# Normalised S5 and mLSTM block with product-key routed expert layer

A Trainium2 kernel in raw Bass, and a series of changes to it. Each change is traced through the code, then its result is given.

The kernel normalises the input, runs an S5 state-space branch and four mLSTM heads, merges them into a residual and adds a product-key expert layer. The sync queue streams weight units into the two slots of `raw`; the scalar engine makes the high part and the vector engine (in the query loop, GpSimd) the remainder, so that `mm3` forms each product from three matmuls. Projections alternate between the two PSUM banks of `mm`, with `proj_done` counting finished projections and `proj_free` counting emptied banks. Each engine runs its own program, and semaphores attached to the producing instructions order buffers between engines. Chains on one vector queue are ordered too, by step counts such as `pk_step`.

## The inputs

The reference program's inputs, by name, type and shape:

~~~text
x: float32 [1, 512, 2048]
norm1_g: float32 [1, 2048]
w_in: float32 [1, 2048, 7688]
lam_re: float32 [1, 32, 64]
lam_im: float32 [1, 32, 64]
log_dt: float32 [1, 32]
b_re: float32 [1, 32, 64, 16]
b_im: float32 [1, 32, 64, 16]
c_re: float32 [1, 32, 16, 64]
c_im: float32 [1, 32, 16, 64]
d_skip: float32 [1, 512]
w_glu: float32 [1, 512, 4096]
conv_w: float32 [1, 4, 1536]
conv_b: float32 [1, 1536]
w_q: float32 [1, 4, 384, 384]
w_k: float32 [1, 4, 384, 384]
w_v: float32 [1, 4, 384, 384]
b_i: float32 [1, 4]
b_f: float32 [1, 4]
mh_gain: float32 [1, 1536]
mlstm_skip: float32 [1, 1536]
w_mlstm_out: float32 [1, 1536, 2048]
w_out: float32 [1, 2048, 2048]
norm2_g: float32 [1, 2048]
w_query: float32 [1, 2048, 2048]
key1: float32 [1, 8, 128, 128]
key2: float32 [1, 8, 128, 128]
expert_u: float32 [1, 16384, 2048]
expert_v: float32 [1, 16384, 2048]
norm_f_g: float32 [2048]
~~~

## The kernel

This version passes the check below. Parts that the changes do not touch are left out, as marked.

~~~python
from contextlib import ExitStack
import numpy as np
import concourse.bass as bass
from concourse import mybir
ALU = mybir.AluOpType
ACT = mybir.ActivationFunctionType
AX_X = mybir.AxisListType.X
F32 = mybir.dt.float32
F32R = mybir.dt.float32r
I32 = mybir.dt.int32
U32 = mybir.dt.uint32
P = 128
T = 512
D = 2048
KC = D // P
SSM_W, ML_W, HEADS, HD = 512, 1536, 4, 384
SC, MC, HC = SSM_W // P, ML_W // P, HD // P
TB = T // P
STATE, GROUP, GROUPS = 64, 16, 32
PH, NKEY, TOPK = 8, 128, 16
EPS = 1e-6
UNIT = 2048
U_SSM, U_XM, U_Z, U_GA, U_GB = 0, 4, 16, 28, 44
U_GLU, U_QKV, U_YB, U_WO, U_WQ = 60, 68, 76, 92, 108
U_EXP = 124
GROUPS_E = 32
N_STREAM = U_EXP + 8 * GROUPS_E
O_GLU, O_QKV, O_YB, O_WO, O_WQ, O_EXP = 60, 92, 132, 148, 164, 180
V_G1, V_G2, V_GF, V_DSKIP, V_CW, V_CB, V_GAIN, V_SKIP = 0, 16, 32, 48, 52, 100, 112, 124
V_LRE, V_LIM, V_LDT, V_BI, V_BF, N_VEC = 136, 152, 168, 184, 185, 186
LOG2E, LN2_HI, LN2_LO = 1.4426950408889634, 0.693359375, -2.12194440e-4
ROUND = 12582912.0
HALF_PI = (1.5703125, 4.837512969970703125e-4, 7.54978995489188216e-8)
NEG_BIG = -3.0e38
S5_STEPS, ML_STEPS, PK_STEPS = 164, 27, 67
def build(nc, a, out_d):
    ctx = ExitStack()
    with ctx:
        base = (nc.sbuf_base + 63) // 64 * 64
        room = nc.sbuf_usable_end - base
        def S(name, shape, dt, kb):
            size = 4 * int(np.prod(shape[1:]))
            assert kb * 1024 + size <= room, (name, kb * 1024 + size, room)
            return nc.alloc_sbuf_tensor_at(name, shape, dt, offset=base + int(kb * 1024))
        def sem(name):
            return ctx.enter_context(nc.semaphore(name))
# ... lines 47 to 149 left out
        def bank(name):
            return ctx.enter_context(nc.psum_tensor(name, [P, T], F32))
# ... lines 152 to 158 left out
        spill = nc.dram_tensor("spill", (56, P, T), F32).ap()
        ya_d = nc.dram_tensor("ya_d", (KC, P, T), F32).ap()
        gates_d = nc.dram_tensor("gates_d", (3, HEADS, T), F32).ap()
        g_d = nc.dram_tensor("g_d", (16, P, P, 32), F32).ap()
# ... lines 163 to 189 left out
        xr_in = [sem("xr_in0"), sem("xr_in1")]
        key_in, khi_done, klo_done = sem("key_in"), sem("khi_done"), sem("klo_done")
        qhi_done, sco_done, sco_free = sem("qqhi_done"), sem("sco_done"), sem("sco_free")
        gsub_done, gexp_done, eqm_done, slot_done = sem("gsub_done"), sem("gexp_done"), sem("eqm_done"), sem("slot_done")
        eq_done = sem("eq_done")
        tr_done, trc_done = sem("tr_done"), sem("trc_done")
        hot_done, hot_used, gps_free = sem("hot_done"), sem("hot_used"), sem("gps_free")
        gst_out = [sem("gst_out0"), sem("gst_out1")]
        g_in = sem("g_in")
        af_done, acthi_done, actlo_done = sem("af_done"), sem("acthi_done"), sem("actlo_done")
        v_done, v_free = sem("v_done"), sem("v_free")
        fin_done, fin_out = sem("fin_done"), [sem("fin_out0"), sem("fin_out1")]
        dve_step, pool_step = sem("dve_step"), sem("pool_step")
        s5_step, ml_step, pk_step = sem("s5_step"), sem("ml_step"), sem("pk_step")
        waited = sem("waited")
        ms_done, msd_done = sem("ms_done"), sem("msd_done")
        block = ctx.enter_context(nc.Block())
        @block.sync
        def _(sp):
            for i in range(4):
                sp.dma_start(x[:, 4 * i:4 * i + 4, :], a["xT"][:, 4 * i:4 * i + 4, :]).then_inc(x_in[i], 16)
            for k in range(2):
                sp.dma_start(raw[:, k, :], a["stream"][k]).then_inc(raw_in[k], 16)
            with sp.Fori(1, N_STREAM // 2) as m:
                for k in range(2):
                    sp.wait_ge(hi_done, 2 * m + k - 1)
                    sp.wait_ge(lo_done, 2 * m + k - 1)
                    sp.dma_start(raw[:, k, :], a["stream"][2 * m + k]).then_inc(raw_in[k], 16)
        @block.gpsimd
        def _(pool):
            n = [0]
            def step(ins):
                n[0] += 1
                ins.then_inc(pool_step, 1)
                pool.wait_ge(pool_step, n[0])
            pool.dma_start(vec[:], a["vecs"]).then_inc(vec_in, 16)
            pool.memset(ones[:], 1.0).then_inc(const_done, 1)
            pool.dma_start(wif[:], a["wif"]).then_inc(wif_in, 16)
            pool.dma_start(craw[:], a["c_tab"]).then_inc(craw_in, 16)
# ... lines 229 to 231 left out
            pool.affine_select(out=ident[:], in_=ident[:], compare_op=ALU.not_equal, fill=1.0, base=0,
                               pattern=[[-1, P]], channel_multiplier=1).then_inc(const_done, 1)
            pool.affine_select(out=tri[:], in_=tri[:], compare_op=ALU.is_ge, fill=0.0, base=0,
                               pattern=[[1, P]], channel_multiplier=-1).then_inc(const_done, 1)
            pool.iota(iota[:], [[1, P]], base=0, channel_multiplier=0,
                      allow_small_or_imprecise_dtypes=True).then_inc(const_done, 1)
            pool.wait_ge(gates_done, 1)
            pool.dma_start(gates_d.rearrange("g h t -> h g t"), gout[0:HEADS, :, :]).then_inc(gates_out, 16)
            pool.wait_ge(coef_done, 1)
            pool.wait_ge(proj_free, SC)
            with pool.Fori(0, SC) as c:
                pool.wait_ge(cm_done, 4 * c)
# ... lines 244 to 273 left out
            def glu_block(p, b):
                pool.wait_ge(proj_free, O_GLU + 4 * p + 2 * b + 2)
                pool.wait_ge(sa_in[b], 16 * p + 16)
                pool.tensor_tensor(vt[:, b, :], vt[:, b, :], sa[:, b, :], ALU.mult).then_inc(ya_done, 1)
                pool.wait_ge(ya_done, 2 * p + b + 1)
                pool.dma_start(ya_d[2 * p + b], vt[:, b, :]).then_inc(ya_out[b], 16)
# ... lines 280 to 327 left out
            with pool.Fori(1, KC // 2) as p:
                for b in range(2):
                    pool.wait_ge(proj_free, O_WO + 2 * p + b - 1)
                    pool.dma_start(xres[:, b, :], a["xT"][:, 2 * p + b, :]).then_inc(xr_in[b], 16)
            pool.dma_start(key_raw[:], a["keys"]).then_inc(key_in, 16)
# ... lines 333 to 355 left out
            with pool.Fori(2, GROUPS_E) as g:
                pool.wait_ge(g_in, 16 * g)
                pool.wait_ge(af_done, 4 * g - 4)
                pool.dma_start(gg[:, g % 2, :, :], gg_src[g]).then_inc(g_in, 16)
            with pool.Fori(0, KC // 2) as p:
                for b in range(2):
                    pool.wait_ge(fin_done, 2 * p + b + 1)
                    pool.dma_start(out_d[:, 2 * p + b, :], fin[:, b, :]).then_inc(fin_out[b], 16)
            for b in range(2):
                pool.wait_ge(fin_out[b], 16 * 8)
        @block.scalar
        def _(act):
            def met():
                act.wait_ge(const_done, 4)
            def split_hi(m, k, free=None):
                act.wait_ge(raw_in[k], 16 * m + 16)
                if free is not None:
                    act.wait_ge(*free)
                act.activation(whi[:, k, :], raw[:, k, :], ACT.Copy).then_inc(hi_done, 1)
            def next_hi(m, k, free):
                nm, nk = (m, 1) if k == 0 else (m + 1, 0)
                split_hi(nm, nk, free)
            def squares(r, src):
                for d in range(KC):
                    if 16 * r + d >= 2:
                        act.wait_ge(ssq_done, 16 * r + d - 1)
                    if r == 0 and d % 4 == 0:
                        act.wait_ge(x_in[d // 4], 16)
                    act.activation(sq[:, d % 2, :], src[:, d, :], ACT.Square).then_inc(sq_done, 1)
                act.wait_ge(ms_done, r + 1)
                act.activation(rs[:], ms[:], ACT.Sqrt).then_inc(rt_done, 1)
            act.wait_ge(const_done, 4)
            act.activation(ones_r[:], ones[:], ACT.Copy).then_inc(onesr_done, 1)
            squares(0, x)
            split_hi(0, 0)
            with act.Fori(0, KC) as d:
                met()
                act.wait_ge(xn_done, d + 1)
                act.activation(hn_hi[:, d, :], x[:, d, :], ACT.Copy).then_inc(ahi_done, 1)
            for nu in range(SC):
                next_hi(nu // 2, nu % 2, (proj_done, nu))
                act.wait_ge(proj_done, nu + 1)
                act.activation(uT[:, nu, :], mm[nu % 2][:], ACT.Copy).then_inc(proj_free, 1)
            def spilled(m, k, func):
                next_hi(m, k, (proj_done, 2 * m + k))
                act.wait_ge(proj_done, 2 * m + k + 1)
                act.wait_ge(stage_out[k], 16 * (m - U_XM // 2))
                act.activation(stage[:, k, :], mm[k][:], func).then_inc(proj_free, 1)
                act.wait_ge(proj_free, 2 * m + k + 1)
                act.dma_start(spill[2 * m + k - U_XM], stage[:, k, :]).then_inc(stage_out[k], 16)
            with act.Fori(U_XM // 2, U_Z // 2) as m:
# ... lines 407 to 417 left out
            with act.Fori(0, SC) as c:
# ... lines 419 to 421 left out
                    for r in range(2):
                        act.wait_ge(bu_done, 8 * c + 2 * k + r + 1)
                        if r == 0:
                            act.wait_ge(prot_done, 4 * c + k)
                            act.wait_ge(rot_done, 4 * c + k)
                        act.activation(bus[:, r, :], sb_[r][:], ACT.Copy).then_inc(bus_done, 1)
                    spilled(m, 1, ACT.Sigmoid)
                act.wait_ge(yp_done, c + 1)
                act.activation(dtmp[:, 0, :], dtmp[:, 0, :], ACT.Gelu_apprx_tanh).then_inc(yg_done, 1)
                met()
                act.wait_ge(yg_done, c + 1)
                act.activation(y_hi[:, c, :], dtmp[:, 0, :], ACT.Copy).then_inc(yhi_done, 1)
            with act.Fori(0, 4) as q:
                for k in range(2):
                    next_hi(U_GLU // 2 + q, k, (proj_done, O_GLU + 8 * q + 4 * k))
                    for b in range(2):
                        act.wait_ge(proj_done, O_GLU + 8 * q + 4 * k + 2 * b + 2)
                        act.wait_ge(proj_free, O_GLU + 8 * q + 4 * k + 2 * b - 2)
                        act.activation(sgt[:, b, :], mm[1][:], ACT.Sigmoid).then_inc(sg_done, 1)
            with act.Fori(0, HEADS) as h:
                split_hi(U_QKV // 2 + h, 1, (proj_done, O_QKV + 10 * h))
                act.wait_ge(xm_in, 16 * h + 16)
                for c in range(HC):
                    act.activation(xm_hi[:, c, :], xmr[:, c, :], ACT.Copy).then_inc(xmhi_done, 1)
                for c in range(HC):
                    act.wait_ge(cv_done, 3 * h + c + 1)
                    act.wait_ge(hflo_done, 3 * h)
                    if c == 2:
                        act.wait_ge(xclo_done, 3 * h + 1)
                    act.activation(xcf[:, c % 2, :], cv[:, c % 2, :], ACT.Silu).then_inc(silu_done, 1)
                    met()
                    act.wait_ge(silu_done, 3 * h + c + 1)
                    act.activation(xc_hi[:, 3 * h + c, :], xcf[:, c % 2, :], ACT.Copy).then_inc(xchi_done, 1)
                for j in range(10):
                    act.wait_ge(proj_done, O_QKV + 10 * h + j + 1)
                    if j < 3:
                        act.activation(q_hi[:, j, :], mm[j % 2][:], ACT.Copy).then_inc(qkv_hi_done, 1)
                    elif j < 6:
                        act.activation(k_hi[:, j - 3, :], mm[j % 2][:], ACT.Copy, scale=HD ** -0.5)\
                            .then_inc(qkv_hi_done, 1)
                    else:
                        act.activation(v_hi[:, j - 6, :], mm[j % 2][:, 0:HD], ACT.Copy).then_inc(qkv_hi_done, 1)
                split_hi(U_QKV // 2 + h + 1, 0, (proj_done, O_QKV + 10 * h + 10))
                for s in range(TB):
                    w = T - P * s
                    act.wait_ge(en_done, 4 * h + s + 1)
                    act.activation(ex[:, s % 2, 0:w], ex[:, s % 2, 0:w], ACT.Exp).then_inc(ex_done, 1)
                    act.wait_ge(pf_done, 4 * h + s + 1)
                    act.activation(p_hi[:, s, P * s:T], pf[:, s % 2, 0:w], ACT.Copy).then_inc(phi_done, 1)
                for c in range(HC):
                    act.wait_ge(hc_done, 3 * h + c + 1)
                    act.activation(hsq[c], hh[:, c, :], ACT.Square).then_inc(hsq_done, 1)
                act.wait_ge(msd_done, h + 1)
                act.activation(rs[:], cv[:, 0, :], ACT.Sqrt).then_inc(std_done, 1)
                for c in range(HC):
                    met()
                    act.wait_ge(hf_done, 3 * h + c + 1)
                    act.activation(xc_hi[:, 3 * h + c, :], hh[:, c, :], ACT.Copy).then_inc(hfhi_done, 1)
            with act.Fori(0, KC // 2) as p:
                for k in range(2):
                    next_hi(U_YB // 2 + p, k, (proj_done, O_YB + 2 * p + k))
                    met()
                    act.wait_ge(mt_done, 2 * p + k + 1)
                    act.activation(mg_hi[:, 2 * p + k, :], mt[:, k, :], ACT.Copy).then_inc(mghi_done, 1)
            with act.Fori(0, KC // 2) as p:
                for k in range(2):
                    next_hi(U_WO // 2 + p, k, (proj_done, O_WO + 2 * p + k))
            act.wait_ge(proj_free, O_WQ)
            squares(1, h2)
            with act.Fori(0, KC // 2) as p:
                for k in range(2):
                    met()
                    act.wait_ge(xn_done, KC + 2 * p + k + 1)
                    act.activation(t_hi[:, 2 * p + k, :], xt[:, k, :], ACT.Copy).then_inc(ahi_done, 1)
            act.wait_ge(key_in, 16)
            act.activation(key_hi[:], key_raw[:], ACT.Copy).then_inc(khi_done, 1)
            with act.Fori(0, PH) as hd:
                for k in range(2):
                    next_hi(U_WQ // 2 + hd, k, (proj_done, O_WQ + 2 * hd + k))
                    act.wait_ge(proj_done, O_WQ + 2 * hd + k + 1)
                    act.wait_ge(sco_done, 2 * hd)
                    act.activation(qq_hi[:, k, :], mm[k][:], ACT.Copy).then_inc(qhi_done, 1)
                act.wait_ge(gsub_done, hd + 1)
                act.activation(ge[:], ge[:], ACT.Exp).then_inc(gexp_done, 1)
            for v in range(3):
                act.wait_ge(tr_done, v + 1)
                act.activation(slot_t[:, v, :], (dn, pv[0], pv[1])[v][:], ACT.Copy).then_inc(trc_done, 1)
            act.sem_inc(gps_free, 2)
            with act.Fori(0, 8) as r:
                for s in range(2):
                    act.wait_ge(gst_out[s], 16 * r)
                    with act.Fori(0, 2) as q:
                        for b in range(2):
                            for v in range(2):
                                met()
                                act.wait_ge(hot_used, 16 + 64 * r + 32 * s + 16 * q + 8 * b + 4 * v + 4)
                                act.activation(
                                    gst[:, s, :, :].rearrange("p j (q b v t) -> p q b v j t", q=2, b=2, v=2)
                                    [:, q, b, v, :, :],
                                    sb_[v][:].rearrange("p (t j) -> p j t", t=4), ACT.Copy).then_inc(gps_free, 1)
            for jj in range(4):
                next_hi((U_EXP + jj) // 2, jj % 2, (proj_done, O_EXP + jj))
                act.wait_ge(proj_done, O_EXP + jj + 1)
                if jj >= 2:
                    act.wait_ge(af_done, jj - 1)
                act.activation(gl[:, jj % 2, :], mm[jj % 2][:], ACT.Gelu_apprx_tanh).then_inc(proj_free, 1)
                act.wait_ge(af_done, jj + 1)
                act.activation(act_hi[:, 0, jj, :], af[:, jj % 2, :], ACT.Copy).then_inc(acthi_done, 1)
            with act.Fori(0, GROUPS_E - 1) as g:
                for jj in range(4):
                    m = (U_EXP + 4) // 2 + 4 * g + jj
                    if jj == 0:
                        act.wait_ge(proj_done, O_EXP + 4)
                    split_hi(m, 1, (v_done, 16 * g + 4 * jj))
                    act.wait_ge(proj_done, O_EXP + 4 * g + jj + 5)
                    act.wait_ge(af_done, 4 * g + jj + 3)
                    act.activation(gl[:, jj % 2, :], mm[jj % 2][:], ACT.Gelu_apprx_tanh).then_inc(proj_free, 1)
                    split_hi(m + 1, 0, (proj_done, O_EXP + 4 * g + jj + 5))
                    met()
                    if jj == 0:
                        act.wait_ge(v_done, 16 * g)
                    act.wait_ge(af_done, 4 * g + jj + 5)
                    act.activation(act_hi[:, (g + 1) % 2, jj, :], af[:, jj % 2, :], ACT.Copy).then_inc(acthi_done, 1)
            for jj in range(3):
                nu = U_EXP + 4 + 8 * (GROUPS_E - 1) + jj + 1
                split_hi(nu // 2, nu % 2, (v_done, 16 * (GROUPS_E - 1) + 4 * jj))
            act.wait_ge(v_free, 16 * GROUPS_E)
            squares(2, h2)
        @block.vector
        def _(dve):
            n = [0]
            def step(ins):
                n[0] += 1
                ins.then_inc(dve_step, 1)
                dve.wait_ge(dve_step, n[0])
            def stepper(s, at):
                k = [0]
                def one(ins, wait=True, apart=False):
                    k[0] += 1
                    ins.then_inc(s, 1)
                    if wait:
                        dve.wait_ge(s, at + k[0])
                    if apart:
                        carrier()
                return one, k
            def carrier():
                dve.sem_inc(waited, 1)
            def split_lo(m, k):
                dve.wait_ge(hi_done, 2 * m + k + 1)
                dve.tensor_tensor(wlo[:, k, :], raw[:, k, :], whi[:, k, :].bitcast(F32), ALU.subtract)\
                    .then_inc(lo_done, 1)
            def next_lo(m, k):
                nm, nk = (m, 1) if k == 0 else (m + 1, 0)
                split_lo(nm, nk)
            def newton(one, y, ms_, tmp):
                one(dve.tensor_tensor(tmp, y, y, ALU.mult))
                one(dve.tensor_tensor(tmp, tmp, ms_, ALU.mult))
                one(dve.tensor_scalar(tmp, tmp, -0.5, 1.5, ALU.mult, ALU.add))
                one(dve.tensor_tensor(y, y, tmp, ALU.mult))
            def norm_scale(r):
                dve.wait_ge(ssq_done, KC * (r + 1))
                dve.tensor_scalar(ms[:], st[:], 1.0 / D, EPS, ALU.mult, ALU.add).then_inc(ms_done, 1)
                dve.wait_ge(rt_done, r + 1)
                step(dve.reciprocal(rs[:], rs[:]))
                dve.wait_ge(ms_done, r + 1)
                newton(step, rs[:], ms[:], nt[:])
            def cols(v0, nv):
                return vec[:, v0:v0 + nv].rearrange("p (d o) -> p d o", o=1)
            dve.wait_ge(vec_in, 16)
            norm_scale(0)
            def xn(d):
                dve.scalar_tensor_tensor(x[:, d, :], x[:, d, :], cols(V_G1, KC)[:, d, :], rs[:],
                                         ALU.mult, ALU.mult).then_inc(xn_done, 1)
            def xlo(d):
                dve.wait_ge(ahi_done, d + 1)
                dve.tensor_tensor(hn_lo[:, d, :], x[:, d, :], hn_hi[:, d, :].bitcast(F32), ALU.subtract)\
                    .then_inc(alo_done, 1)
            split_lo(0, 0)
            xn(0)
# ... lines 601 to 606 left out
            C = {}
            def col(name):
                if name not in C:
                    C[name] = len(C)
                return cw[:, C[name], :]
            def ts(o, i, s1, s2, o1, o2=None):
                step(dve.tensor_scalar(o, i, s1, s2, o1, o2) if o2 is not None else
                     dve.tensor_scalar(o, i, s1, None, o1))
            def tt(o, i, j, op):
                step(dve.tensor_tensor(o, i, j, op))
            def stt(o, i, s, j, o1, o2):
                step(dve.scalar_tensor_tensor(o, i, s, j, o1, o2))
            radius = col("radius")
            def exp_of(o, i):
                xx, nn, rr, qq = col("xx"), col("nn"), col("rr"), col("qq")
                ts(xx, i, -88.02, 89.0, ALU.max, ALU.min)
                ts(nn, xx, LOG2E, ROUND, ALU.mult, ALU.add)
                ts(nn, nn, -ROUND, None, ALU.add)
                stt(rr, nn, -LN2_HI, xx, ALU.mult, ALU.add)
                stt(rr, nn, -LN2_LO, rr, ALU.mult, ALU.add)
                ts(qq, rr, 1.0 / 5040, None, ALU.mult)
                for c in (1.0 / 720, 1.0 / 120, 1.0 / 24, 1.0 / 6, 0.5, 1.0):
                    stt(qq, qq, c, rr, ALU.add, ALU.mult)
                ts(xx.bitcast(I32), nn, 127.0, 8388608.0, ALU.add, ALU.mult)
                stt(o, qq, 1.0, xx, ALU.add, ALU.mult)
# ... lines 632 to 735 left out
            with dve.Fori(0, SC) as c:
                one, count = stepper(s5_step, S5_STEPS * c)
                dve.wait_ge(chunk_done, c + 1)
                for k in range(4):
# ... lines 740 to 759 left out
                    dve.wait_ge(bus_done, 8 * c + 2 * k + 2)
                    one(dve.tensor_tensor(dtmp[:, 0, :], bus[:, 0, :], tc_, ALU.mult), wait=False)
                    one(dve.tensor_tensor(dtmp[:, 1, :], bus[:, 1, :], ts_, ALU.mult))
                    dve.tensor_tensor(rin[:, 0, :], dtmp[:, 0, :], dtmp[:, 1, :], ALU.add).then_inc(rot_done, 1)
# ... lines 764 to 770 left out
                    dve.wait_ge(scan_done, 8 * c + 2 * k + 2)
                    one(dve.tensor_tensor(dtmp[:, 0, :], wst[:, 0, :], tc_, ALU.mult), wait=False)
                    one(dve.tensor_tensor(dtmp[:, 1, :], wst[:, 1, :], ts_, ALU.mult))
                    dve.wait_ge(cm_done, 4 * c + k)
# ... lines 775 to 782 left out
            with dve.Fori(0, 4) as q:
                for k in range(2):
                    next_lo(U_GLU // 2 + q, k)
                    for b in range(2):
                        f = 4 * q + 2 * k + b
                        dve.wait_ge(sg_done, f + 1)
                        dve.wait_ge(ya_out[b], 16 * (2 * q + k))
                        dve.tensor_tensor(vt[:, b, :], mm[0][:], sgt[:, b, :], ALU.mult).then_inc(proj_free, 2)
            for b in range(2):
                dve.wait_ge(ya_out[b], 16 * 8)
            with dve.Fori(0, HEADS) as h:
# ... lines 794 to 796 left out
                def conv(c):
                    dve.wait_ge(silu_done, 3 * h + 1 if c == 2 else 3 * h)
                    o, i = cv[:, c % 2, :], xmr[:, c, :]
                    tap = [cols(V_CW + MC * j, MC)[:, 3 * h + c, :] for j in range(4)]
                    one(dve.tensor_scalar(o, i, tap[3], cols(V_CB, MC)[:, 3 * h + c, :], ALU.mult, ALU.add))
                    for lag in (1, 2, 3):
                        ins = dve.scalar_tensor_tensor(o[:, lag:T], i[:, 0:T - lag], tap[3 - lag], o[:, lag:T],
                                                       ALU.mult, ALU.add)
                        if lag < 3:
                            one(ins)
                        else:
                            ins.then_inc(cv_done, 1)
                def conv_lo(c):
                    dve.wait_ge(xchi_done, 3 * h + c + 1)
                    dve.tensor_tensor(xc_lo[:, 3 * h + c, :], xcf[:, c % 2, :],
                                      xc_hi[:, 3 * h + c, :].bitcast(F32), ALU.subtract).then_inc(xclo_done, 1)
# ... lines 813 to 818 left out
                for j in range(10):
                    dve.wait_ge(qkv_hi_done, 10 * h + j + 1)
                    src = mm[j % 2]
                    if j < 3:
                        dve.tensor_tensor(q_lo[:, j, :], src[:], q_hi[:, j, :].bitcast(F32), ALU.subtract)\
                            .then_inc(proj_free, 1)
                    elif j < 6:
                        dve.scalar_tensor_tensor(k_lo[:, j - 3, :], src[:], HD ** -0.5,
                                                 k_hi[:, j - 3, :].bitcast(F32), ALU.mult, ALU.subtract)\
                            .then_inc(proj_free, 1)
                    else:
                        dve.tensor_tensor(v_lo[:, j - 6, :], src[:, 0:HD], v_hi[:, j - 6, :].bitcast(F32),
                                          ALU.subtract).then_inc(proj_free, 1)
                split_lo(U_QKV // 2 + h + 1, 0)
                def exponent(s):
                    dve.tensor_scalar(ex[:, s % 2, 0:T - P * s], m_bc[:, P * s:T], gcol[:, s:s + 1], 0.0,
                                      ALU.add, ALU.min).then_inc(en_done, 1)
# ... lines 836 to 865 left out
                for c in range(HC):
                    one(dve.tensor_tensor(hh[:, c, :], hh[:, c, :], rs[:], ALU.mult), wait=False)
                    dve.wait_ge(xs_done, 3 * h + c + 1)
                    one(dve.tensor_scalar(xcf[:, c % 2, :], xcf[:, c % 2, :], cols(V_SKIP, MC)[:, 3 * h + c, :], None,
# ... lines 870 to 877 left out
            with dve.Fori(0, KC // 2) as p:
                for k in range(2):
                    next_lo(U_YB // 2 + p, k)
                    dve.wait_ge(yl_in[k], 32 * p + 32)
                    dve.wait_ge(proj_done, O_YB + 2 * p + k + 1)
                    dve.tensor_tensor(mt[:, k, :], mm[k][:], sbl[:, k, :], ALU.mult).then_inc(proj_free, 1)
                    dve.wait_ge(proj_free, O_YB + 2 * p + k + 1)
                    dve.tensor_tensor(mt[:, k, :], mt[:, k, :], yal[:, k, :], ALU.add).then_inc(mt_done, 1)
                    dve.wait_ge(mghi_done, 2 * p + k + 1)
                    dve.tensor_tensor(mg_lo[:, 2 * p + k, :], mt[:, k, :], mg_hi[:, 2 * p + k, :].bitcast(F32),
                                      ALU.subtract).then_inc(mglo_done, 1)
            with dve.Fori(0, KC // 2) as p:
                for k in range(2):
                    next_lo(U_WO // 2 + p, k)
                    dve.wait_ge(xr_in[k], 16 * p + 16)
                    dve.wait_ge(proj_done, O_WO + 2 * p + k + 1)
                    dve.tensor_tensor(h2[:, 2 * p + k, :], mm[k][:], xres[:, k, :], ALU.add).then_inc(proj_free, 1)
            norm_scale(1)
            def tn(d, k):
                dve.wait_ge(alo_done, KC + d - 1)
                dve.scalar_tensor_tensor(xt[:, k, :], h2[:, d, :], cols(V_G2, KC)[:, d, :], rs[:],
                                         ALU.mult, ALU.mult).then_inc(xn_done, 1)
            def tlo(d, k):
                dve.wait_ge(ahi_done, KC + d + 1)
                dve.tensor_tensor(t_lo[:, d, :], xt[:, k, :], t_hi[:, d, :].bitcast(F32), ALU.subtract)\
                    .then_inc(alo_done, 1)
            tn(0, 0)
            with dve.Fori(0, KC // 2 - 1) as p:
                for k in range(2):
                    tn(2 * p + k + 1, (k + 1) % 2)
                    tlo(2 * p + k, k)
            tn(KC - 1, 1)
            tlo(KC - 2, 0)
            tlo(KC - 1, 1)
            dve.wait_ge(khi_done, 1)
            dve.tensor_tensor(key_lo[:], key_raw[:], key_hi[:].bitcast(F32), ALU.subtract).then_inc(klo_done, 1)
            def top16(one, vals, vo_, io_):
                width = vals.shape[-1]
                one(dve.max(vo_[:, 0:8], vals), apart=True)
                one(dve.max_index(io_[:, 0:8], vo_[:, 0:8], vals), wait=False)
                one(dve.match_replace(tw[:, 0:width], vo_[:, 0:8], vals, NEG_BIG), apart=True)
                one(dve.max(vo_[:, 8:16], tw[:, 0:width]), apart=True)
                one(dve.max_index(io_[:, 8:16], vo_[:, 8:16], tw[:, 0:width]), apart=True)
            with dve.Fori(0, PH) as hd:
                one, count = stepper(pk_step, PK_STEPS * hd)
                for k in range(2):
                    dve.wait_ge(qhi_done, 2 * hd + k + 1)
                    dve.tensor_tensor(qq_lo[:, k, :], mm[k][:], qq_hi[:, k, :].bitcast(F32), ALU.subtract)\
                        .then_inc(proj_free, 1)
                for k in range(2):
                    dve.wait_ge(sco_done, 2 * hd + k + 1)
                    carrier()
                    for tb in range(TB):
                        top16(one, sb_[k][:, tb * NKEY:(tb + 1) * NKEY], v12[:, k, tb, :], i12u[:, k, tb, :])
                    dve.tensor_copy(i12[:, k, :, :], i12u[:, k, :, :]).then_inc(sco_free, 1)
                one(dve.tensor_tensor(cand[:], v12[:, 0, :, :].unsqueeze(3).to_broadcast([P, TB, TOPK, TOPK]),
                                      v12[:, 1, :, :].unsqueeze(2).to_broadcast([P, TB, TOPK, TOPK]), ALU.add),
                    apart=True)
                for tb in range(TB):
                    top16(one, cand[:, tb, :, :].rearrange("p a b -> p (a b)"), tv[:, tb, :], pos[:, tb, :])
                dve.tensor_tensor(ge[:], tv[:], tv[:, :, 0:1].to_broadcast([P, TB, TOPK]), ALU.subtract)\
                    .then_inc(gsub_done, 1)
                one(dve.tensor_scalar(ab_u[:, 0, :, :], pos[:], 4, None, ALU.logical_shift_right), wait=False)
                one(dve.tensor_scalar(ab_u[:, 1, :, :], pos[:], 15, None, ALU.bitwise_and))
                one(dve.tensor_copy(ab[:], ab_u[:]))
                for r in range(2):
                    dve.wait_ge(sco_free, 2 * hd + 2)
                    dve.tensor_tensor(eqs[r], iota[:, 0:TOPK].unsqueeze(1).to_broadcast([P, TB * TOPK, TOPK]),
                                      ab[:, r, :, :].rearrange("p b k -> p (b k)").unsqueeze(2)
                                      .to_broadcast([P, TB * TOPK, TOPK]), ALU.is_equal).then_inc(eq_done, 1)
                dve.wait_ge(gexp_done, hd + 1)
                one(dve.tensor_reduce(gz[:, 0, :], ge[:], AX_X, ALU.add))
                one(dve.reciprocal(gz[:, 1, :], gz[:, 0, :]))
                one(dve.tensor_tensor(slot[:, 0, :, hd, :], ge[:], gz[:, 1, :].unsqueeze(2)
                                      .to_broadcast([P, TB, TOPK]), ALU.mult), wait=False)
                for r in range(2):
                    dve.wait_ge(eqm_done, 2 * hd + r + 1)
# ... lines 955 to 961 left out
                    for b, hot in enumerate((hot_a, hot_b)):
                        t0 = 32 * rs_i + 16 * q + 8 * b
                        for w in range(8):
                            dve.wait_ge(hot_used, t0 + w + 1)
                            dve.tensor_scalar(hot[:, w, 0, :], iota[:], it[:, t0 + w, :], gt_[:, t0 + w, :],
                                              ALU.is_equal, ALU.mult).then_inc(hot_done, 1)
                            dve.tensor_scalar(hot[:, w, 1, :], iota[:], jt[:, t0 + w, :], None,
                                              ALU.is_equal).then_inc(hot_done, 1)
            def gated(par, jj, num, slot_af):
                dve.wait_ge(proj_free, O_EXP + num + 1)
                dve.tensor_tensor(af[:, slot_af, :].rearrange("p (n t) -> p n t", n=16),
                                  gl[:, slot_af, :].rearrange("p (n t) -> p n t", n=16),
                                  gg[:, par, :, :].rearrange("p n (j t) -> p n j t", j=4)[:, :, jj, :],
                                  ALU.mult).then_inc(af_done, 1)
            def act_low(par, jj, num, slot_af):
                dve.wait_ge(acthi_done, num + 1)
                dve.tensor_tensor(act_lo[:, par, jj, :], af[:, slot_af, :], act_hi[:, par, jj, :].bitcast(F32),
                                  ALU.subtract).then_inc(actlo_done, 1)
            def add_down(g, jj):
                for b in range(4):
                    dve.wait_ge(v_done, 16 * g + 4 * jj + b + 1)
                    dve.tensor_tensor(h2[:, 4 * jj + b, :], h2[:, 4 * jj + b, :], vo[b][:], ALU.add)\
                        .then_inc(v_free, 1)
# ... lines 985 to 1011 left out
        def _(pe):
            def mm3(out, lh, ll, rh, rl, start, stop):
                pe.matmul(out, lh, rh, start=start, stop=False)
                pe.matmul(out, lh, rl, start=False, stop=False)
                return pe.matmul(out, ll, rh, start=False, stop=stop)
            def w(k, c0, width=P):
                return whi[:, k, c0:c0 + width], wlo[:, k, c0:c0 + width]
            def proj(m, k, o, rh, rl, kc=KC, b=None, c0=0, wait=True):
                if wait:
                    pe.wait_ge(lo_done, 2 * m + k + 1)
                pe.wait_ge(proj_free, o - 1)
                out = mm[k if b is None else b][:]
                for d in range(kc):
                    last = mm3(out, *w(k, c0 + P * d), rh[:, d, :], rl[:, d, :], d == 0, d == kc - 1)
                last.then_inc(proj_done, 1)
            def sum_squares(r):
                for d in range(KC):
                    pe.wait_ge(sq_done, KC * r + d + 1)
                    pe.matmul(st[:], ones[:], sq[:, d % 2, :], start=(d == 0), stop=(d == KC - 1))\
                        .then_inc(ssq_done, 1)
            pe.wait_ge(const_done, 4)
            sum_squares(0)
            pe.wait_ge(lo_done, 1)
            for d in range(KC):
                pe.wait_ge(alo_done, d + 1)
                last = mm3(mm[0][:], *w(0, P * d), hn_hi[:, d, :], hn_lo[:, d, :], d == 0, d == KC - 1)
            last.then_inc(proj_done, 1)
# ... lines 1039 to 1051 left out
            def s5_out(c, k):
                pe.wait_ge(out_r_done, 4 * c + k + 1)
                pe.matmul(dn[32 * k:32 * k + 32, :], cc[:, 0, k, :], rout[:, 0, :], start=True, stop=False)
                pe.wait_ge(out_i_done, 4 * c + k + 1)
                pe.matmul(dn[32 * k:32 * k + 32, :], cc[:, 1, k, :], rout[:, 1, :], start=False, stop=True)\
                    .then_inc(cm_done, 1)
            with pe.Fori(0, SC) as c:
                for k in range(4):
# ... lines 1060 to 1069 left out
                    for r in range(2):
                        pe.matmul(sb_[r][:], bc[rows, r, :], uc[rows, :], start=True, stop=True).then_inc(bu_done, 1)
                    proj(m, 1, 2 * m + 1, hn_hi, hn_lo)
                s5_out(c, 3)
# ... lines 1074 to 1079 left out
            with pe.Fori(0, HEADS) as h:
# ... lines 1081 to 1083 left out
                for part, k in enumerate((0, 1)):
                    pe.wait_ge(lo_done, 2 * ma + k + 1)
                    for ob in range(HC):
                        j = 3 * part + ob
                        pe.wait_ge(proj_free, o + j - 1)
                        for d in range(HC):
                            last = mm3(mm[j % 2][:], *w(k, HD * d + P * ob), xc_hi[:, 3 * h + d, :],
# ... lines 1091 to 1093 left out
                for s in range(TB):
                    j = 6 + s
                    pe.wait_ge(proj_free, o + j - 1)
                    for d in range(HC):
                        vh, vl = w(0, 3 * HD, HD) if d == 0 else w(1, (2 + d) * HD, HD)
# ... lines 1099 to 1101 left out
                def scores(s):
                    pe.wait_ge(pf_done, 4 * h + s - 1 if s >= 2 else 4 * h)
                    ks = slice(P * s, P * s + P)
                    for d in range(HC):
                        last = mm3(sb_[s % 2][:, 0:T - P * s], k_hi[:, d, ks], k_lo[:, d, ks],
                                   q_hi[:, d, P * s:T], q_lo[:, d, P * s:T], d == 0, d == HC - 1)
                    last.then_inc(s_done, 1)
                def den(s):
                    pe.wait_ge(plo_done, 4 * h + s + 1)
                    pe.matmul(dn[:, P * s:T], ones_r[:], p_hi[:, s, P * s:T], start=(s == 0), stop=False)
                    return pe.matmul(dn[:, P * s:T], ones_r[:], p_lo[:, s, P * s:T], start=False, stop=(s == TB - 1))
# ... lines 1113 to 1179 left out
            def down(k, g, act_par, m, v0):
                pe.wait_ge(lo_done, 2 * m + k + 1)
                pe.wait_ge(actlo_done, 4 * g + 4)
                pe.wait_ge(v_free, v0)
                for b in range(4):
                    for jj in range(4):
                        last = mm3(vo[b][:], *w(k, 512 * jj + P * b), act_hi[:, act_par, jj, :],
                                   act_lo[:, act_par, jj, :], jj == 0, jj == 3)
                    last.then_inc(v_done, 1)
# ... lines 1189 to 1200 left out
def _blocks(w):
    din, f = w.shape
    return w.reshape(din // P, P, f // P, P).transpose(2, 1, 0, 3).reshape(f // P, P, din)
# ... lines 1204 to 1229 left out
    def put(at, x):
        x = x.reshape(-1, P).T
        v[:, at:at + x.shape[1]] = x
# ... lines 1233 to 1246 left out
def _s5_tables(i):
    b_tab = np.zeros((SC + 1, P, 2, P), np.float32)
    c_tab = np.zeros((P, 2, 16, 32), np.float32)
    for g in range(GROUPS):
        c, k, half = g // 8, g // 2 % 4, g % 2
        ch, st = 32 * k + GROUP * half, STATE * half
        for r, (b, cm) in enumerate((("b_re", "c_re"), ("b_im", "c_im"))):
            b_tab[c, ch:ch + GROUP, r, st:st + STATE] = i[b][0, g].T
            c_tab[st:st + STATE, r, g // 2, GROUP * half:GROUP * half + GROUP] = i[cm][0, g].T
    return b_tab, c_tab
def kernel(**inputs):
# ... lines 1258 to 1273 left out
    args = {n: nc.dram_tensor(n, v.shape, F32, kind="ExternalInput").ap() for n, v in arrays.items()}
    out = nc.dram_tensor("out", (P, KC, T), F32, kind="ExternalOutput").ap()
# ... lines 1276 to 1280 left out
~~~

## The check

Each version is built for the chip and then run in the instruction-level simulator with its race detector on. The run must end, and the outputs must be finite and agree with the reference within bounds. A version can fail by a data race (a PSUM bank conflict among them), a semaphore race, a deadlock, NaN or inf, wrong values, a read of memory that it has not written, or a refusal by the build. The simulator fills memory that was never written with NaN and refuses most reads of bytes that still belong to an earlier tile.

## Change 1, to the kernel above

~~~diff
--- before.py
+++ after.py
@@ -894,7 +894,6 @@
                     dve.tensor_tensor(h2[:, 2 * p + k, :], mm[k][:], xres[:, k, :], ALU.add).then_inc(proj_free, 1)
             norm_scale(1)
             def tn(d, k):
-                dve.wait_ge(alo_done, KC + d - 1)
                 dve.scalar_tensor_tensor(xt[:, k, :], h2[:, d, :], cols(V_G2, KC)[:, d, :], rs[:],
                                          ALU.mult, ALU.mult).then_inc(xn_done, 1)
             def tlo(d, k):
@@ -913,11 +912,11 @@
             dve.tensor_tensor(key_lo[:], key_raw[:], key_hi[:].bitcast(F32), ALU.subtract).then_inc(klo_done, 1)
             def top16(one, vals, vo_, io_):
                 width = vals.shape[-1]
-                one(dve.max(vo_[:, 0:8], vals), apart=True)
+                one(dve.max(vo_[:, 0:8], vals))
                 one(dve.max_index(io_[:, 0:8], vo_[:, 0:8], vals), wait=False)
-                one(dve.match_replace(tw[:, 0:width], vo_[:, 0:8], vals, NEG_BIG), apart=True)
-                one(dve.max(vo_[:, 8:16], tw[:, 0:width]), apart=True)
-                one(dve.max_index(io_[:, 8:16], vo_[:, 8:16], tw[:, 0:width]), apart=True)
+                one(dve.match_replace(tw[:, 0:width], vo_[:, 0:8], vals, NEG_BIG))
+                one(dve.max(vo_[:, 8:16], tw[:, 0:width]))
+                one(dve.max_index(io_[:, 8:16], vo_[:, 8:16], tw[:, 0:width]))
             with dve.Fori(0, PH) as hd:
                 one, count = stepper(pk_step, PK_STEPS * hd)
                 for k in range(2):
~~~

The change drops the `alo_done` wait at the head of `tn` and the `apart=True` arguments in `top16`, so no `carrier()` follows those steps. Two things are to be checked: whether each write of `xt[:, k, :]` in `tn` comes after every read of that slot's earlier contents, and whether the `pk_step` waits alone order each `top16` read of `vo_` and `tw` after its write.

`tn(d, k)` writes slot `d % 2` of `xt`. That slot's earlier contents are read by the activation into `t_hi` and by `tlo` for `d - 2`. The vector queue holds `tn(0, 0)`, then in trip 0 `tn(1, 1)`, `tlo(0, 0)`, `tn(2, 0)`. `tlo(0, 0)` waits for `ahi_done` at 17, so the activation's read of slot 0 is over. `tlo(0, 0)` then reads slot 0 itself and signals its end through `alo_done`, but `tn(2, 0)`, next on the queue, has no wait left. The Trainium skill's VectorE page says that a held instruction starts after all earlier ones have finished and that one not held starts earlier; nothing holds this one. Its write of slot 0 is unordered against that read.

In `top16`, `one` still raises `pk_step` and, except at step 2, waits. Step 1 is waited for before `vo_[:, 0:8]` is read, step 3 before `tw` is read, step 4 before `vo_[:, 8:16]` is read. These reads are ordered. The data race lies in `tn`.

Verdict: it fails with a data race.

Result: the version failed with a data race.

~~~text
RaceCondition: Single-core race (core 0)
WRITE(xt_62) without proper synchronization with prior op READ(xt_62) which is DVE instruction #1389, but this WRITE is only synchronized with DVE instructions through #1387.
Prior Instruction I-3516 : DVE TensorTensor out=[dt.float32r@t_lo_123_set:R[DVE_tmp_3523][[8192, 128], [1, 512]]] in=[dt.float32@xt_62_set:[[1024, 128], [1, 512]], dt.float32@t_hi_122_set:R[DVE_tmp_3521][[8192, 128], [1, 512]]] op=AluOpType.subtract  update:S[alo_done]++1
[cut]
~~~

## Change 2, to the kernel above

This one passes the check and is taken as given; later changes start from it.

~~~diff
--- before.py
+++ after.py
@@ -926,13 +926,11 @@
                         .then_inc(proj_free, 1)
                 for k in range(2):
                     dve.wait_ge(sco_done, 2 * hd + k + 1)
-                    carrier()
                     for tb in range(TB):
                         top16(one, sb_[k][:, tb * NKEY:(tb + 1) * NKEY], v12[:, k, tb, :], i12u[:, k, tb, :])
                     dve.tensor_copy(i12[:, k, :, :], i12u[:, k, :, :]).then_inc(sco_free, 1)
                 one(dve.tensor_tensor(cand[:], v12[:, 0, :, :].unsqueeze(3).to_broadcast([P, TB, TOPK, TOPK]),
-                                      v12[:, 1, :, :].unsqueeze(2).to_broadcast([P, TB, TOPK, TOPK]), ALU.add),
-                    apart=True)
+                                      v12[:, 1, :, :].unsqueeze(2).to_broadcast([P, TB, TOPK, TOPK]), ALU.add))
                 for tb in range(TB):
                     top16(one, cand[:, tb, :, :].rearrange("p a b -> p (a b)"), tv[:, tb, :], pos[:, tb, :])
                 dve.tensor_tensor(ge[:], tv[:], tv[:, :, 0:1].to_broadcast([P, TB, TOPK]), ALU.subtract)\
~~~

## Change 3, on top of change 2

~~~diff
--- before.py
+++ after.py
@@ -201,7 +201,6 @@
         fin_done, fin_out = sem("fin_done"), [sem("fin_out0"), sem("fin_out1")]
         dve_step, pool_step = sem("dve_step"), sem("pool_step")
         s5_step, ml_step, pk_step = sem("s5_step"), sem("ml_step"), sem("pk_step")
-        waited = sem("waited")
         ms_done, msd_done = sem("ms_done"), sem("msd_done")
         block = ctx.enter_context(nc.Block())
         @block.sync
@@ -365,8 +364,6 @@
                 pool.wait_ge(fin_out[b], 16 * 8)
         @block.scalar
         def _(act):
-            def met():
-                act.wait_ge(const_done, 4)
             def split_hi(m, k, free=None):
                 act.wait_ge(raw_in[k], 16 * m + 16)
                 if free is not None:
@@ -389,7 +386,6 @@
             squares(0, x)
             split_hi(0, 0)
             with act.Fori(0, KC) as d:
-                met()
                 act.wait_ge(xn_done, d + 1)
                 act.activation(hn_hi[:, d, :], x[:, d, :], ACT.Copy).then_inc(ahi_done, 1)
             for nu in range(SC):
@@ -428,7 +424,6 @@
                     spilled(m, 1, ACT.Sigmoid)
                 act.wait_ge(yp_done, c + 1)
                 act.activation(dtmp[:, 0, :], dtmp[:, 0, :], ACT.Gelu_apprx_tanh).then_inc(yg_done, 1)
-                met()
                 act.wait_ge(yg_done, c + 1)
                 act.activation(y_hi[:, c, :], dtmp[:, 0, :], ACT.Copy).then_inc(yhi_done, 1)
             with act.Fori(0, 4) as q:
@@ -449,7 +444,6 @@
                     if c == 2:
                         act.wait_ge(xclo_done, 3 * h + 1)
                     act.activation(xcf[:, c % 2, :], cv[:, c % 2, :], ACT.Silu).then_inc(silu_done, 1)
-                    met()
                     act.wait_ge(silu_done, 3 * h + c + 1)
                     act.activation(xc_hi[:, 3 * h + c, :], xcf[:, c % 2, :], ACT.Copy).then_inc(xchi_done, 1)
                 for j in range(10):
@@ -474,13 +468,11 @@
                 act.wait_ge(msd_done, h + 1)
                 act.activation(rs[:], cv[:, 0, :], ACT.Sqrt).then_inc(std_done, 1)
                 for c in range(HC):
-                    met()
                     act.wait_ge(hf_done, 3 * h + c + 1)
                     act.activation(xc_hi[:, 3 * h + c, :], hh[:, c, :], ACT.Copy).then_inc(hfhi_done, 1)
             with act.Fori(0, KC // 2) as p:
                 for k in range(2):
                     next_hi(U_YB // 2 + p, k, (proj_done, O_YB + 2 * p + k))
-                    met()
                     act.wait_ge(mt_done, 2 * p + k + 1)
                     act.activation(mg_hi[:, 2 * p + k, :], mt[:, k, :], ACT.Copy).then_inc(mghi_done, 1)
             with act.Fori(0, KC // 2) as p:
@@ -490,7 +482,6 @@
             squares(1, h2)
             with act.Fori(0, KC // 2) as p:
                 for k in range(2):
-                    met()
                     act.wait_ge(xn_done, KC + 2 * p + k + 1)
                     act.activation(t_hi[:, 2 * p + k, :], xt[:, k, :], ACT.Copy).then_inc(ahi_done, 1)
             act.wait_ge(key_in, 16)
@@ -513,7 +504,6 @@
                     with act.Fori(0, 2) as q:
                         for b in range(2):
                             for v in range(2):
-                                met()
                                 act.wait_ge(hot_used, 16 + 64 * r + 32 * s + 16 * q + 8 * b + 4 * v + 4)
                                 act.activation(
                                     gst[:, s, :, :].rearrange("p j (q b v t) -> p q b v j t", q=2, b=2, v=2)
@@ -537,7 +527,6 @@
                     act.wait_ge(af_done, 4 * g + jj + 3)
                     act.activation(gl[:, jj % 2, :], mm[jj % 2][:], ACT.Gelu_apprx_tanh).then_inc(proj_free, 1)
                     split_hi(m + 1, 0, (proj_done, O_EXP + 4 * g + jj + 5))
-                    met()
                     if jj == 0:
                         act.wait_ge(v_done, 16 * g)
                     act.wait_ge(af_done, 4 * g + jj + 5)
@@ -556,16 +545,12 @@
                 dve.wait_ge(dve_step, n[0])
             def stepper(s, at):
                 k = [0]
-                def one(ins, wait=True, apart=False):
+                def one(ins, wait=True):
                     k[0] += 1
                     ins.then_inc(s, 1)
                     if wait:
                         dve.wait_ge(s, at + k[0])
-                    if apart:
-                        carrier()
                 return one, k
-            def carrier():
-                dve.sem_inc(waited, 1)
             def split_lo(m, k):
                 dve.wait_ge(hi_done, 2 * m + k + 1)
                 dve.tensor_tensor(wlo[:, k, :], raw[:, k, :], whi[:, k, :].bitcast(F32), ALU.subtract)\
@@ -894,7 +879,6 @@
                     dve.tensor_tensor(h2[:, 2 * p + k, :], mm[k][:], xres[:, k, :], ALU.add).then_inc(proj_free, 1)
             norm_scale(1)
             def tn(d, k):
-                dve.wait_ge(alo_done, KC + d - 1)
                 dve.scalar_tensor_tensor(xt[:, k, :], h2[:, d, :], cols(V_G2, KC)[:, d, :], rs[:],
                                          ALU.mult, ALU.mult).then_inc(xn_done, 1)
             def tlo(d, k):
@@ -913,11 +897,11 @@
             dve.tensor_tensor(key_lo[:], key_raw[:], key_hi[:].bitcast(F32), ALU.subtract).then_inc(klo_done, 1)
             def top16(one, vals, vo_, io_):
                 width = vals.shape[-1]
-                one(dve.max(vo_[:, 0:8], vals), apart=True)
+                one(dve.max(vo_[:, 0:8], vals))
                 one(dve.max_index(io_[:, 0:8], vo_[:, 0:8], vals), wait=False)
-                one(dve.match_replace(tw[:, 0:width], vo_[:, 0:8], vals, NEG_BIG), apart=True)
-                one(dve.max(vo_[:, 8:16], tw[:, 0:width]), apart=True)
-                one(dve.max_index(io_[:, 8:16], vo_[:, 8:16], tw[:, 0:width]), apart=True)
+                one(dve.match_replace(tw[:, 0:width], vo_[:, 0:8], vals, NEG_BIG))
+                one(dve.max(vo_[:, 8:16], tw[:, 0:width]))
+                one(dve.max_index(io_[:, 8:16], vo_[:, 8:16], tw[:, 0:width]))
             with dve.Fori(0, PH) as hd:
                 one, count = stepper(pk_step, PK_STEPS * hd)
                 for k in range(2):
~~~

The change deletes `met`, `carrier`, the `apart` option and the `waited` semaphore with their printed uses, and also the `alo_done` wait in `tn`. Two things are to be checked: whether each activation that followed a `met()` call is ordered after its producer by its remaining waits, and whether `tn` writes a slot of `xt` only after `tlo` has finished reading that slot.

`const_done` is raised by the memset of `ones`, the two `affine_select` instructions and the `iota`: four increments. The scalar queue waits for 4 at its head, before the activation into `ones_r`, so each later `met()` repeated a condition already met. The waits that name a producer remain: `xn_done`, `yg_done`, `silu_done`, `hf_done`, `mt_done`, `hot_used`, `af_done`. This place holds.

For `xt` the vector queue runs `tn(0, 0)`, `tn(1, 1)`, `tlo(0, 0)`, `tn(2, 0)`. `tlo(0, 0)` subtracts `t_hi` from slot 0; `tn(2, 0)` overwrites slot 0 directly behind it. The last wait on the queue before that write is `tlo`'s own `dve.wait_ge(ahi_done, KC + d + 1)` at 17. It shows that the activation has read slot 0 and, through `xn_done`, that `tn(0, 0)` has finished. It stands before the read in `tlo(0, 0)`, so it says nothing about that read's end. Only `alo_done` carries that end, and `tn` no longer waits on it. The write races with the read.

Verdict: it fails with a data race.

Result: the version failed with a data race.

~~~text
RaceCondition: Single-core race (core 0)
WRITE(xt_62) without proper synchronization with prior op READ(xt_62) which is DVE instruction #1389, but this WRITE is only synchronized with DVE instructions through #1387.
Prior Instruction I-3492 : DVE TensorTensor out=[dt.float32r@t_lo_123_set:R[DVE_tmp_3499][[8192, 128], [1, 512]]] in=[dt.float32@xt_62_set:[[1024, 128], [1, 512]], dt.float32@t_hi_122_set:R[DVE_tmp_3497][[8192, 128], [1, 512]]] op=AluOpType.subtract  update:S[alo_done]++1
[cut]
~~~

## Change 4, on top of change 2

~~~diff
--- before.py
+++ after.py
@@ -365,8 +365,6 @@
                 pool.wait_ge(fin_out[b], 16 * 8)
         @block.scalar
         def _(act):
-            def met():
-                act.wait_ge(const_done, 4)
             def split_hi(m, k, free=None):
                 act.wait_ge(raw_in[k], 16 * m + 16)
                 if free is not None:
@@ -389,7 +387,6 @@
             squares(0, x)
             split_hi(0, 0)
             with act.Fori(0, KC) as d:
-                met()
                 act.wait_ge(xn_done, d + 1)
                 act.activation(hn_hi[:, d, :], x[:, d, :], ACT.Copy).then_inc(ahi_done, 1)
             for nu in range(SC):
@@ -428,7 +425,6 @@
                     spilled(m, 1, ACT.Sigmoid)
                 act.wait_ge(yp_done, c + 1)
                 act.activation(dtmp[:, 0, :], dtmp[:, 0, :], ACT.Gelu_apprx_tanh).then_inc(yg_done, 1)
-                met()
                 act.wait_ge(yg_done, c + 1)
                 act.activation(y_hi[:, c, :], dtmp[:, 0, :], ACT.Copy).then_inc(yhi_done, 1)
             with act.Fori(0, 4) as q:
@@ -449,7 +445,6 @@
                     if c == 2:
                         act.wait_ge(xclo_done, 3 * h + 1)
                     act.activation(xcf[:, c % 2, :], cv[:, c % 2, :], ACT.Silu).then_inc(silu_done, 1)
-                    met()
                     act.wait_ge(silu_done, 3 * h + c + 1)
                     act.activation(xc_hi[:, 3 * h + c, :], xcf[:, c % 2, :], ACT.Copy).then_inc(xchi_done, 1)
                 for j in range(10):
@@ -474,13 +469,11 @@
                 act.wait_ge(msd_done, h + 1)
                 act.activation(rs[:], cv[:, 0, :], ACT.Sqrt).then_inc(std_done, 1)
                 for c in range(HC):
-                    met()
                     act.wait_ge(hf_done, 3 * h + c + 1)
                     act.activation(xc_hi[:, 3 * h + c, :], hh[:, c, :], ACT.Copy).then_inc(hfhi_done, 1)
             with act.Fori(0, KC // 2) as p:
                 for k in range(2):
                     next_hi(U_YB // 2 + p, k, (proj_done, O_YB + 2 * p + k))
-                    met()
                     act.wait_ge(mt_done, 2 * p + k + 1)
                     act.activation(mg_hi[:, 2 * p + k, :], mt[:, k, :], ACT.Copy).then_inc(mghi_done, 1)
             with act.Fori(0, KC // 2) as p:
@@ -490,7 +483,6 @@
             squares(1, h2)
             with act.Fori(0, KC // 2) as p:
                 for k in range(2):
-                    met()
                     act.wait_ge(xn_done, KC + 2 * p + k + 1)
                     act.activation(t_hi[:, 2 * p + k, :], xt[:, k, :], ACT.Copy).then_inc(ahi_done, 1)
             act.wait_ge(key_in, 16)
@@ -513,7 +505,6 @@
                     with act.Fori(0, 2) as q:
                         for b in range(2):
                             for v in range(2):
-                                met()
                                 act.wait_ge(hot_used, 16 + 64 * r + 32 * s + 16 * q + 8 * b + 4 * v + 4)
                                 act.activation(
                                     gst[:, s, :, :].rearrange("p j (q b v t) -> p q b v j t", q=2, b=2, v=2)
@@ -537,7 +528,6 @@
                     act.wait_ge(af_done, 4 * g + jj + 3)
                     act.activation(gl[:, jj % 2, :], mm[jj % 2][:], ACT.Gelu_apprx_tanh).then_inc(proj_free, 1)
                     split_hi(m + 1, 0, (proj_done, O_EXP + 4 * g + jj + 5))
-                    met()
                     if jj == 0:
                         act.wait_ge(v_done, 16 * g)
                     act.wait_ge(af_done, 4 * g + jj + 5)
@@ -556,16 +546,12 @@
                 dve.wait_ge(dve_step, n[0])
             def stepper(s, at):
                 k = [0]
-                def one(ins, wait=True, apart=False):
+                def one(ins, wait=True):
                     k[0] += 1
                     ins.then_inc(s, 1)
                     if wait:
                         dve.wait_ge(s, at + k[0])
-                    if apart:
-                        carrier()
                 return one, k
-            def carrier():
-                dve.sem_inc(waited, 1)
             def split_lo(m, k):
                 dve.wait_ge(hi_done, 2 * m + k + 1)
                 dve.tensor_tensor(wlo[:, k, :], raw[:, k, :], whi[:, k, :].bitcast(F32), ALU.subtract)\
@@ -913,11 +899,11 @@
             dve.tensor_tensor(key_lo[:], key_raw[:], key_hi[:].bitcast(F32), ALU.subtract).then_inc(klo_done, 1)
             def top16(one, vals, vo_, io_):
                 width = vals.shape[-1]
-                one(dve.max(vo_[:, 0:8], vals), apart=True)
+                one(dve.max(vo_[:, 0:8], vals))
                 one(dve.max_index(io_[:, 0:8], vo_[:, 0:8], vals), wait=False)
-                one(dve.match_replace(tw[:, 0:width], vo_[:, 0:8], vals, NEG_BIG), apart=True)
-                one(dve.max(vo_[:, 8:16], tw[:, 0:width]), apart=True)
-                one(dve.max_index(io_[:, 8:16], vo_[:, 8:16], tw[:, 0:width]), apart=True)
+                one(dve.match_replace(tw[:, 0:width], vo_[:, 0:8], vals, NEG_BIG))
+                one(dve.max(vo_[:, 8:16], tw[:, 0:width]))
+                one(dve.max_index(io_[:, 8:16], vo_[:, 8:16], tw[:, 0:width]))
             with dve.Fori(0, PH) as hd:
                 one, count = stepper(pk_step, PK_STEPS * hd)
                 for k in range(2):
~~~

The change deletes `met`, `carrier` and the `apart` option with their printed uses, while the `waited` semaphore stays allocated and `tn` keeps its `alo_done` wait. Two things are to be checked: whether the `pk_step` waits order each `top16` read of `vo_` and `tw` after its write, and whether each activation that followed `met()` is ordered after its producer by its remaining waits.

Each `top16` call makes five steps on `pk_step`. Step 1 writes `vo_[:, 0:8]` and is waited for before steps 2 and 3 read it. Step 2, with `wait=False`, writes `io_`, and step 3 writes `tw`, so the two share only inputs. The wait after step 3 needs both increments and precedes step 4, which reads `tw` and writes `vo_[:, 8:16]`. Step 5 reads both after the wait for step 4. Its own wait ends the call, so the next call's write of `tw` follows it. The `carrier()` calls only raised `waited`, on which no printed line waits, after these waits; each read stays ordered.

`met()` waited for `const_done` at 4. The four increments come from the `ones` memset, two `affine_select` instructions and the `iota`, and the scalar queue already waits for 4 before its first activation. Each activation keeps the wait on its producer: `xn_done`, `yg_done`, `silu_done`, `hf_done`, `mt_done`, `hot_used` or `af_done`, with unchanged values. Deleting `met()` removes no ordering.

Verdict: it passes the check.

Result: the version passed the check.
